# A change to a kernel

A Trainium2 kernel in raw Bass. Each change is traced through the code before it is run; then its result is given, and at the end why.

## The inputs

From the reference program:

~~~python
D_MODEL = 1024
BATCH = 1
SEQ = 512
DEPTH = 1
CHUNK = 64
N_MEM = 256
EPS = 1e-6
NEG_INF = -1e30
N_NORMS = 6
BRANCH_DIM = D_MODEL // 2
N_BRANCH = 3
HEAD_DIM = 64
A_Q_HEADS = BRANCH_DIM // HEAD_DIM
A_KV_HEADS = 2
A_GROUP = A_Q_HEADS // A_KV_HEADS
A_Q_DIM = A_Q_HEADS * HEAD_DIM
A_KV_DIM = A_KV_HEADS * HEAD_DIM
WINDOW = 128
WINDOW_CHUNKS = WINDOW // CHUNK
ATT_BLOCK = 128
SGU_CHUNK = 128
SGU_GROUPS = 4
SGU_DIM = BRANCH_DIM
SGU_GROUP_DIM = SGU_DIM // SGU_GROUPS
POOL_WINDOWS = (2, 4, 8, 16)
POOL_GROUPS = 4
POOL_DIM = BRANCH_DIM
POOL_GROUP_DIM = POOL_DIM // POOL_GROUPS
IN_SIZES = (A_Q_DIM, A_KV_DIM, A_KV_DIM, SGU_DIM, SGU_DIM, POOL_DIM, N_BRANCH * D_MODEL)
IN_DIM = A_Q_DIM + 2 * A_KV_DIM + 2 * SGU_DIM + POOL_DIM + N_BRANCH * D_MODEL
MEM_HEADS = 4
MEM_HEAD_DIM = 128
MEM_DIM = MEM_HEADS * MEM_HEAD_DIM
D_FF = 4 * D_MODEL
MLA_HEADS = 8
MLA_Q_RANK = 384
MLA_KV_RANK = 256
MLA_NOPE_DIM = 64
MLA_ROPE_DIM = 32
MLA_V_DIM = 64
FOX_HEADS = 8
def setup_inputs(seed=0):
    out = dict(first_inputs(seed))
    for name, value in second_inputs(seed + 1).items():
        if name != "x":
            out[name + "_2"] = value
    return out
def setup_inputs(seed=0):
    import zlib
    import numpy as np
    out = dict(_drawn_inputs(seed))
    spreads = {}
    factors = {'attn_sinks': 8.0,
     'b_ada_2': 8.0,
     'norm1_g_2': 8.0,
     'mla_qa_g_2': 8.0,
     'mla_kva_g_2': 8.0,
     'w_uq_2': 4.902,
     'mla_q_g_2': 8.0,
     'mla_k_g_2': 8.0,
     'fox_q_g_2': 8.0,
     'fox_k_g_2': 8.0,
     'b_f_2': 4.184,
     'norm2_g_2': 8.0}
    for name, (base, spread) in spreads.items():
        noise = np.random.default_rng([zlib.crc32(name.encode()), seed]).standard_normal(out[name].shape)
        drawn = base * np.exp(spread * noise) if base else spread * noise
        out[name] = __import__('jax').numpy.asarray(drawn.astype(out[name].dtype))
    for name, factor in factors.items():
        out[name] = (out[name] * factor).astype(out[name].dtype)
    return out
~~~

## The kernel

This version passes the check below. Parts that the changes do not touch are left out, as marked.

~~~python
import math
from contextlib import ExitStack
import numpy as np
import concourse.bass as bass
from concourse import mybir
F32 = mybir.dt.float32
U32 = mybir.dt.uint32
I32 = mybir.dt.int32
ALU = mybir.AluOpType
ACT = mybir.ActivationFunctionType
AX_X = mybir.AxisListType.X
P = 128
# ... lines 13 to 16 left out
W = TH * P
D = 1024
KB = D // P
N_MEM = 256
EPS = 1e-6
FAR = 1e30
FF_BLOCKS = 32
# ... lines 24 to 26 left out
TOPK = 16
HEADS = 8
# ... lines 29 to 79 left out
ROWS = {}
_at = 0
for _name, _n in (("sinks", 8), ("b_f", 8), ("mla_q_g", QK - 64), ("mla_k_g", QK - 64)):
    ROWS[_name] = slice(_at, _at + _n)
    _at += _n
N_ROWS = _at
# ... lines 86 to 111 left out
ON_VECTOR = 3
# ... lines 113 to 122 left out
for _h in range(HALVES):
    for _name, _n in OUTS:
# ... lines 125 to 127 left out
        _at += _n if _h else _n - EARLY_OUTS.get(_name, 0)
# ... lines 129 to 137 left out
ADDED = {(h, name): 5 * h + n + 3 for h in range(HALVES) for n, name in enumerate(("z1", "x1", "z2", "x2", "z3"))}
# ... lines 139 to 145 left out
STAGES = ("norm0", "sgu", "qkv", "band", "sp", "branch0", "branch1", "branch2", "out", "norm1", "q_mem", "mem", "o_mem",
          "norm2", "up", "down", "norm3", "cq", "lat", "fox_qk", "turn", "mla", "fturn", "fox", "o2", "h2", "pq", "end")
# ... lines 148 to 151 left out
class Steps:
    def __init__(self, eng, own):
        self.eng, self.own, self.count = eng, own, {}
    def __call__(self, ins, sem=None):
        sem = self.own if sem is None else sem
        n = self.count.get(sem.name, 0) + 1
# ... lines 158 to 164 left out
    def at(self, hf, stage, part=0.0):
# ... lines 166 to 177 left out
        last = HALF_ROWS - 1 - V_LAG
        return self.dot(V_LAG + min(i, last)) + max(i - last, 0) * self.TAIL + self.BEHIND
class Between:
    def __init__(self, work):
        self.work, self.next = work, next(work)
    def until(self, now):
        while self.next is not None and self.next <= now:
            self.next = next(self.work, None)
    def rest(self):
        while self.next is not None:
            self.next = next(self.work, None)
def attention_plan():
    plan = {}
    u = g = r = 0
    ro_prev = None
    for hf in range(HALVES):
        for kind, heads in (("band", 8), ("mem", 4), ("mla", 8), ("fox", 8)):
            units = []
            for tl in range(TH):
                t = TH * hf + tl
                for h in range(heads):
                    if kind == "band":
                        blocks = [tl, tl + 1] if t else [1]
                    elif kind == "mem":
                        blocks = [0, 1]
                    else:
                        blocks = list(range(t + 1))
                    units.append(dict(u=u, g=g, t=t, tl=tl, hf=hf, h=h, blocks=blocks, last=h == heads - 1))
                    u += 1
                g += 1
            n = len(units)
            ends = {}
            for i in range(n + 6):
                if 2 <= i <= n + 1:
                    units[i - 2]["r"] = r
                    r += 1
                if 3 <= i <= n + 2 and units[i - 3]["last"]:
                    ends[i + 2] = units[i - 3]
                if i in ends:
                    ends[i]["ro"], ends[i]["ro_prev"] = r, ro_prev
                    ro_prev = r
                    r += 1
            plan[hf, kind] = dict(units=units, heads=heads, dv=512 // heads, end=u, ends=ends)
    return plan
def build(nc, T, out):
    plan = attention_plan()
    pace = Pace()
    with ExitStack() as ctx:
# ... lines 226 to 262 left out
        merged = region(F0 + 6752, KB, W)
# ... lines 264 to 268 left out
        hid = region(F0, FF_BLOCKS, W)
        probs = region(S0, 3, 512)
        probsT = region(S0 + 1536, 2, 512)
        o_tok = region(S0 + 2560, 512)
# ... lines 273 to 309 left out
        rows = sb("rows", [P, N_ROWS])
# ... lines 311 to 327 left out
        mx, neg_m, row_sum, sink_e = [sm(2 * HEADS).rearrange("p (a b) -> p a b", a=2) for _ in range(4)]
# ... lines 329 to 361 left out
        rows_d = nc.dram_tensor("rows_d", (1, 3 * D), F32).ap()
        x2_d = nc.dram_tensor("x2_d", (P, TH, D), F32).ap()
        psum_all = ctx.enter_context(nc.psum_tensor("bank", [P, 8 * 512], F32))
        psum = [psum_all[:, i * 512:(i + 1) * 512] for i in range(8)]
        turn_bank, y_bank = psum[4], psum[6:8]
        early_bank = psum[6:8]
        o2_bank = [[psum[6], psum[7]], [psum[4], None]]
        o_bank, pt_bank, s_bank = psum[0], (psum[1], psum[2]), (psum[3], psum[5])
        rbc = psum[5][:, 0:W]
        names = ("consts_in cols_in rows_in x_in mem_in sgu_in sgu_back cnt_in ada_b_in pos_in sub_in rows_back gn2_in mem_back mla_back fox_back "
                 "vfox_back x2_back mem_saved kv_saved mla_saved rows_saved x2_saved "
                 "w_used x0_ready lin_ready lin_evacuated sq_ready sq_added rstd_ready rbc_ready h_ready mem_ready "
                 "ones_ready acc_zero sig_c x_ready silu_ready v_sq_ready vstd_ready vs_ready wsp_ready yb_ready pooled_ready "
                 "early_ready early_evacuated gates_ready q_zero prev_ready merged_ready rq_ready r4_ready hid_ready hid_squared mod_ready ada_used cqn_ready "
                 "s_ready neg_ready p_ready pt_ready pt_copied av_done o_normed sink_arg sink_exp "
# ... lines 377 to 380 left out
        S = {n: sem(n) for n in names}
# ... lines 382 to 387 left out
        def _(sp):
            w = T["w_stream"]
            done = [0]
            def weights(hf, last):
                first = done[0] - hf * len(ORDER[0])
                for c in ORDER[hf][first:last]:
                    n = done[0]
                    if n >= RING:
                        sp.wait_ge(S["w_used"], n - RING + 1)
                    sp.dma_start(ring[:, n % RING, :], w[c]).then_inc(w_landed[n % RING], 16)
                    done[0] += 1
            sp.dma_start(cols[:, :], T["cols"]).then_inc(S["cols_in"], 16)
# ... lines 400 to 405 stand in the diff
                    sp.wait_ge(S["lin_evacuated"], LIN[0]["end"])
                    sp.dma_start(region(Z0, 1024), T["sgu_rows"].to_broadcast([P, 1024])).then_inc(S["sgu_back"], 16)
                    sp.dma_start(w_pool, T["w_pool"]).then_inc(S["sgu_back"], 16)
                    sp.dma_start(w_spT, T["w_spT"]).then_inc(S["sgu_back"], 16)
                    weights(1, ORDER[1].index(FIRST_CHUNK["out"]) + RING + 1)
# ... lines 411 to 414 left out
                    weights(1, ORDER[1].index(FIRST_CHUNK["fox_v"]))
# ... lines 416 to 419 left out
                    weights(1, o2 + RING - 1)
                    sp.wait_ge(S["kv_saved"], 32)
                    mla = plan[1, "mla"]["units"]
# ... lines 423 to 425 left out
                    sp.wait_ge(S["av_done"], plan[1, "mla"]["end"])
                    sp.dma_start(v_mla[:, 0:TH, :], v_fox_d).then_inc(S["vfox_back"], 16)
                sp.wait_ge(S["av_done"], plan[hf, "fox"]["end"])
# ... lines 429 to 431 left out
                else:
                    sp.wait_ge(S["rows_saved"], 16)
                    sp.dma_start(region(F0 + 2048, 3 * D), rows_d.to_broadcast([P, 3 * D])).then_inc(S["rows_back"], 16)
                sp.dma_start(sub_keys, T["sub_keys"]).then_inc(S["sub_in"], 16)
                if hf == 0:
                    sp.wait_ge(S["lin_evacuated"], LIN[0]["o2"])
                    sp.dma_start(xT, T["xT"][1]).then_inc(S["x_in"], 16)
                weights(hf, pq + RING)
# ... lines 440 to 442 left out
                weights(hf, len(ORDER[hf]))
# ... lines 444 to 450 left out
        @block.gpsimd
        def _(gp):
            gp.memset(ones[:, :], 1.0).then_inc(S["ones_ready"], 1)
# ... lines 454 to 459 stand in the diff
            gp.dma_start(w_spT, T["w_spT"]).then_inc(S["sgu_in"], 16)
            gp.dma_start(inv_cnt[:, :, :].rearrange("p a b -> p (a b)"), T["inv_cnt"].to_broadcast([P, 4 * POOL_PAD])).then_inc(S["cnt_in"], 16)
            gp.dma_start(rows[:, :], T["rows"].to_broadcast([P, N_ROWS])).then_inc(S["rows_in"], 16)
            gp.dma_start(pos_i[:, :], T["positions"]).then_inc(S["pos_in"], 16)
            gp.wait_ge(S["acc_zero"], 1)
            gp.dma_start(mod[0:1, :, :].rearrange("p a b -> p (a b)"), T["b_ada"]).then_inc(S["ada_b_in"], 16)
            for p in range(48):
                if p >= ADA_RING:
                    gp.wait_ge(S["ada_used"], p - ADA_RING + 1)
                k, s = p // 6, p % 6
                gp.dma_start(ada_ring[:, p % ADA_RING, :], T["w_ada"][k * P:(k + 1) * P, s * D:(s + 1) * D]).then_inc(ada_landed[p % ADA_RING], 16)
            gp.wait_ge(S["lin_evacuated"], LIN[0]["cq"])
            gp.dma_start(mod[:, 0, :], T["norm2_g"].to_broadcast([P, D])).then_inc(S["gn2_in"], 16)
            gp.wait_ge(S["gain2_ready"], 1)
            gp.dma_start(rows_d, mod[0:1, 2:5, :].rearrange("p a b -> p (a b)")).then_inc(S["rows_saved"], 16)
            def gather(rows_buf, table, slot, where, landed):
                gp.indirect_dma_start(rows_buf[slot], None, table,
                                      bass.IndirectOffsetOnAxis(ap=where, axis=0)).then_inc(landed[slot], 16)
            def gather_u(n):
                t, j = n // ROWS_PER_TILE, n % ROWS_PER_TILE
                if j % TOPK == 0:
                    gp.wait_ge(S["routed"], n // TOPK + 1)
                if n == 0:
                    gp.wait_ge(S["h2_ready"], TH)
                    gp.wait_ge(S["rows_saved"], 16)
                if n >= U_BUFS:
                    before = before_in_slot(n, U_BUFS, U_MORE, U_WIDE)
                    if before is not None:
                        gp.wait_ge(S["u_used"], before + 1)
                    else:
                        gp.wait_ge(S["lin_evacuated"], LIN[1]["end"])
                gather(u_buf, T["peer_u"], u_slot(n)[0], idx[:, t % 2, j:j + 1], u_landed)
            def gather_v(n):
                k, col = n // PAIR, n % PAIR // TOPK * TOPK + group_of(n)
                if n % PAIR == 0:
                    gp.wait_ge(S["idxT_ready"], k + 1)
                if n >= V_BUFS:
                    before = before_in_slot(n, V_BUFS, V_MORE, V_WIDE)
                    if before is not None:
                        gp.wait_ge(S["v_used"], before // N_CG + 1)
                    else:
                        gp.wait_ge(S["lin_evacuated"], LIN[1]["end"])
# ... lines 502 to 514 left out
        def _(pe):
# ... lines 516 to 520 left out
            mm = pe.matmul
            EARLY, LATE, FIRST = 4.0, 5.0, 4.0
            def tick(us):
                clock[0] += us
                if experts_now[0] is not None:
                    experts_now[0].until(clock[0] - LATE)
            def fill():
                if experts_now[0] is not None:
# ... lines 529 to 540 left out
            def bank():
# ... lines 542 to 545 left out
                return psum[(lin[0] - 1) % 4]
# ... lines 547 to 549 left out
            def linear_fm(src, n_chunks, kb=KB, first_wait=None):
                for c in range(n_chunks):
                    w = take()
                    for m in range(KB // kb):
                        b = bank()
                        for k in range(kb):
                            if first_wait is not None and c == 0 and m == 0:
                                first_wait(k)
                            last = mmw(b[:, 0:W], w[:, (m * kb + k) * P:(m * kb + k + 1) * P], src[:, k, :],
                                       start=k == 0, stop=k == kb - 1)
                        results(last)
                    release[0] += 1
                    tick(3.55)
            def tok_chunks(banks, src, c0, c1, n_chunks, width, kb=KB, first_wait=None):
                for c in range(c0, c1):
                    w = take()
                    for kk in range(kb // n_chunks):
                        k = c * (kb // n_chunks) + kk
                        if first_wait is not None:
                            first_wait(k)
# ... lines 570 to 575 left out
            def linear_tok(src, n_chunks, width, kb=KB, first_wait=None):
                banks = [bank() for _ in range(TH)]
                results(tok_chunks(banks, src, 0, n_chunks, n_chunks, width, kb, first_wait), TH)
            norms = [0]
            sq_seen = [0]
            def sums_of_added(hf, name, b=None):
                b = bank() if b is None else b
                n, other = (KB, KB - 1) if name[0] == "z" else (KB // 2, 1)
# ... lines 584 to 591 left out
            def sums(nb, first=0, sq=sqT, b=None, each=1):
                b = bank() if b is None else b
                for k in range(nb):
# ... lines 595 to 597 left out
                    for t in range(TH):
                        last = mm(b[:, t:t + 1], sq[:, first + k, t * P:(t + 1) * P], ones[:, 0:1],
                                  start=k == 0 and t == 0, stop=k == nb - 1, skip_group_check=True)
                results(last)
            def spread(may_fill=False, r=rstd):
# ... lines 603 to 606 left out
                for t in range(TH):
                    last = mm(rbc[:, t * P:(t + 1) * P], r[:, t:t + 1].to_broadcast([P, P]), ident, start=True, stop=True)
# ... lines 609 to 614 left out
            def mod_row(s):
                for half in range(2):
                    b = bank()
                    results(mm(b[:, :], ones[:, :], mod[:, s, half * 512:(half + 1) * 512], start=True, stop=True))
# ... lines 619 to 634 left out
            def mod_early():
                done = 0
                pe.wait_ge(S["ada_used"], 48)
                for half in range(2):
                    mm(early_bank[half][:, :], ones[:, :], mod[:, 5, half * 512:(half + 1) * 512], start=True, stop=True)\
# ... lines 640 to 643 left out
                for j in range(2 * KB):
                    last = mm(early_bank[0][:, j:j + 1], mod[:, 0:2, :].rearrange("p a b -> p (a b)")[:, j * P:(j + 1) * P], ones[:, 0:1],
# ... lines 646 to 677 left out
                                if kk == 1 and t == tiles[-1]:
                                    release[0] += 1
                                done += 1
                                yield done
# ... lines 682 to 688 stand in the diff
                        pe.wait_ge(S["pt_copied"], r - 1)
                for i in range(n + 6):
                    if i < n:
                        x = units[i]
# ... lines 693 to 695 left out
                        b0, nk = x["blocks"][0], len(x["blocks"]) * P
                        mm(s_bank[u % 2][:, 0:nk], q_of(x), k_of(x, b0 * P, nk), start=True, stop=True).then_inc(S["s_ready"], 1)
                        if i == 1:
                            fill()
                    if 2 <= i <= n + 1:
                        x = units[i - 2]
                        u = x["u"]
                        pe.wait_ge(S["p_ready"], u + 1)
                        turned_room(x["r"])
                        for j in range(len(x["blocks"])):
                            last = pe.transpose(pt_bank[x["r"] % 2][:, j * P:(j + 1) * P], probs[:, u % 3, j * P:(j + 1) * P], ident)
                        last.then_inc(S["pt_ready"], 1)
                    if 3 <= i <= n + 2:
                        x = units[i - 3]
# ... lines 710 to 723 stand in the diff
                        last.then_inc(S["pt_ready"], 1)
                    while early is not None and early_done < by_step(total, steps, i):
                        early_done = next(early)
                    tick(each)
                pe.wait_ge(S["pt_copied"], ends[max(ends)]["ro"] + 1)
            def turn_idx(k):
# ... lines 730 to 732 left out
                for h in range(PH):
                    last = mm(turn_bank[:, h * TOPK:(h + 1) * TOPK], placed_e[:, h * P:(h + 1) * P], cst[:, CST["group"]],
# ... lines 735 to 742 left out
            def combine(b):
# ... lines 744 to 752 left out
                for half in range(2):
                    for s in range(N_CG):
                        lo = h % PH * WIDE + i * P + s * CG
                        slot, _ = v_slot(N_CG * b + s)
                        last = mm(y_bank[half][s * CG:(s + 1) * CG, :], w_wide[:, lo:lo + CG],
# ... lines 758 to 778 left out
            def dense(hf):
# ... lines 780 to 783 left out
                if hf == 0:
# ... lines 785 to 787 left out
                    tok_chunks(banks, x0T, 0, 2, 4, 512, first_wait=x0_block)
                    pe.wait_ge(S["ones_ready"], 2)
                    sums_of_added(0, "x0", b_sums)
                    results(tok_chunks(banks, x0T, 2, 4, 4, 512, first_wait=x0_block), TH)
# ... lines 792 to 794 left out
                    linear_fm(hT, 4, first_wait=h_block)
                else:
                    linear_tok(hT, 4, 512, first_wait=h_block)
                    linear_fm(hT, 4)
                if hf == 0:
                    spread()
                linear_fm(hT, 4)
                mark("qkv")
                linear_tok(hT, 1, P)
                linear_fm(hT, 5)
                h_seen[0] += KB
                mark("band")
# ... lines 807 to 809 left out
                attend(hf, "band", 2.0,
                       lambda x: q1T[:, x["h"], x["tl"] * P:(x["tl"] + 1) * P],
# ... lines 812 to 817 left out
                for g in range(4):
                    b = bank()
                    for t in range(TH):
                        last = mm(b[:, t * P:(t + 1) * P], vS[:, t, g * P:(g + 1) * P], w_spT[:, g, :], start=True, stop=True)
                    results(last)
                pe.wait_ge(S["pooled_ready"], 4 * (hf + 1))
                for g in range(4):
                    b = bank()
                    results(mm(b[:, 0:W], w_pool[:, g, :], cT[:, g, POOL_PAD:], start=True, stop=True))
                tick(4.0)
                for n, y in enumerate((yaT, uT, ycT)):
                    mark(f"branch{n}")
                    linear_fm(hT, 8 if hf or n else 8 - GATES_EARLY)
                    if n == 1:
                        pe.wait_ge(S["yb_ready"], 4 * (hf + 1))
                    if n == 2:
# ... lines 834 to 841 stand in the diff
                    pe.wait_ge(S["mem_ready"], KB)
                    linear_fm(memT, 1)
                    spread()
                    linear_fm(memT, 3)
# ... lines 846 to 849 left out
                linear_fm(hT, FIRST_OUTS, first_wait=h_block)
                sums_of_added(hf, "x1")
                norms[0] += 1
                linear_fm(hT, 2)
# ... lines 854 to 857 left out
                attend(hf, "mem", 2.2,
                       lambda x: qmT[:, x["h"], x["tl"] * P:(x["tl"] + 1) * P],
# ... lines 860 to 863 left out
                linear_fm(ymT, 4, kb=4)
# ... lines 865 to 874 left out
                mark("up")
                linear_fm(hT, FIRST_OUTS, first_wait=h_block)
                sums_of_added(hf, "x2")
                norms[0] += 1
# ... lines 879 to 890 stand in the diff
                        release[0] += 1
                        tick(3.55)
                    results(last)
                mark("norm3")
# ... lines 895 to 900 left out
                linear_fm(hT, 5, first_wait=h_block)
# ... lines 902 to 911 left out
                def linear_latent(first, nb, width):
                    ws = []
                    for half in range(2):
                        banks = [bank() for _ in range(TH)]
                        for k in range(nb):
                            if half == 0:
                                ws.append(take())
# ... lines 919 to 935 left out
                for t in range(TH):
                    for t_ in range(TH * hf + t + 1):
                        own = t_ == TH * hf + t
                        last = mm(b[:, t * HEADS:(t + 1) * HEADS], tri if own else ones[:, :], f_log[:, t_, :], start=t_ == 0, stop=own)
# ... lines 940 to 954 left out
                attend(hf, "mla", 2.6,
                       lambda x: qT[0:QK, x["h"], x["tl"] * P:(x["tl"] + 1) * P],
# ... lines 957 to 964 left out
                mark("fox")
# ... lines 966 to 968 left out
                attend(hf, "fox", 2.6,
                       lambda x: qT[0:FQK, x["h"], x["tl"] * P:(x["tl"] + 1) * P],
# ... lines 971 to 1059 left out
                for h in range(HEADS):
                    linear_fm(h2T, 2)
# ... lines 1062 to 1072 left out
        def _(ac):
            lin = [0]
            def ready(n=1, between=True):
# ... lines 1076 to 1079 left out
                return psum[(lin[0] - 1) % 4]
            def evac(dst, func=ACT.Copy, width=512, rows_=P, src=None, **kw):
                b = ready()
                s = b[0:rows_, 0:width] if src is None else src(b)
# ... lines 1084 to 1087 left out
            def squares(src_of, nb, wait=None, sq=sqT):
                for k in range(nb):
                    if wait is not None:
# ... lines 1091 to 1093 left out
            def norm_std(width, std=std, times=None):
# ... lines 1095 to 1098 left out
                if times is None:
# ... lines 1100 to 1137 left out
            def attend(hf, kind, dst, early=None):
                units, ends = plan[hf, kind]["units"], plan[hf, kind]["ends"]
                n = len(units)
                if early is not None:
                    next(early)
                for i in range(n + 6):
                    until(hf, kind, i / (n + 6))
                    if i < n:
                        x = units[i]
                        u, pr = x["u"], x["g"] % 2
                        nk = len(x["blocks"]) * P
                        ac.wait_ge(S["neg_ready"], u + 1)
                        if i >= 3:
                            ac.wait_ge(S["pt_ready"], units[i - 3]["r"] + 1)
                        ac.activation(probs[:, u % 3, 0:nk], s_bank[u % 2][:, 0:nk], ACT.Exp,
# ... lines 1153 to 1161 stand in the diff
                        nk = len(x["blocks"]) * P
                        ac.wait_ge(S["pt_ready"], x["r"] + 1)
                        if u >= 2:
                            ac.wait_ge(S["av_done"], u - 1)
                        ac.activation(probsT[:, u % 2, 0:nk], pt_bank[x["r"] % 2][:, 0:nk], ACT.Copy).then_inc(S["pt_copied"], 1)
                    if i in ends:
                        x = ends[i]
                        ac.wait_ge(S["pt_ready"], x["ro"] + 1)
                        ac.activation(dst[:, 0:4, x["tl"] * P:(x["tl"] + 1) * P],
                                      pt_bank[x["ro"] % 2][:, :].rearrange("p (a b) -> p a b", a=4), ACT.Copy).then_inc(S["pt_copied"], 1)
                    if early is not None and i:
# ... lines 1173 to 1176 left out
                assert early is None, kind
            def gate_exp(k):
                ac.wait_ge(S["gate_arg"], k + 1)
                g = gate_w[:, k % 2, :]
                ac.activation(g, g, ACT.Exp).then_inc(S["gate_exp"], 1)
# ... lines 1182 to 1208 left out
            experts_now = Between(experts())
            def until(hf, stage, part=0.0):
                if hf:
                    experts_now.until(pace.at(hf, stage, part))
# ... lines 1213 to 1220 stand in the diff
                    ac.wait_ge(S["cols_in"], 16)
                    ac.activation(silu_c, cols[:, COLS["c"]], ACT.Sigmoid).then_inc(S["sig_c"], 1)
                until(hf, "sgu")
# ... lines 1224 to 1227 left out
                for t in range(TH):
                    evac(vS[:, t, :], ACT.Gelu_apprx_tanh, **(dict(scale=rstd[:, t:t + 1]) if hf == 0 else {}))
# ... lines 1230 to 1249 left out
                until(hf, "band")
                attend(hf, "band", yaT, None if hf else gates_early())
# ... lines 1252 to 1255 left out
                for n in range(3):
                    if n == 0:
                        ac.wait_ge(S["yb_ready"], 4 * (hf + 1))
                    else:
                        ac.wait_ge(S["merged_ready"], 3 * KB * hf + KB * n)
# ... lines 1261 to 1273 left out
                def residual_pair(n, j, gain=None):
                    ac.wait_ge(S["x_ready"], KB // 2 * (3 * hf + n) + j + 1)
                    if gain is not None:
# ... lines 1277 to 1282 left out
                ac.wait_ge(S["merged_ready"], 3 * KB * (hf + 1))
# ... lines 1284 to 1318 left out
                def square_hid(k):
                    ac.wait_ge(S["lin_evacuated"], out_at(LIN[hf], "up_first", "up", k) + 1)
                    ac.activation(hid[:, k, :], hid[:, k, :], ACT.Square).then_inc(S["hid_ready"], 1)
# ... lines 1322 to 1356 left out
                ac.activation(fl_b, fl_b, ACT.Exp, scale=-1.0).then_inc(S["fl_exp"], 1)
# ... lines 1358 to 1434 left out
                if hf == 0:
                    ac.wait_ge(S["kv_saved"], 32)
                    ac.wait_ge(S["x_in"], 32)
# ... lines 1438 to 1467 left out
            for t in range(TH):
                for half in range(2):
                    ac.activation(psum[2 * t + half][:, :], h2_b[:, t, half * 512:(half + 1) * 512], ACT.Copy).then_inc(S["h2_copied"], 1)
            experts_now.rest()
        @block.vector
        def _(ve):
            st = Steps(ve, S["dve_own"])
# ... lines 1475 to 1479 left out
            def factor(sums_out, std=std, rstd=rstd, times=None):
                norms[0] += 1
                ve.wait_ge(S["lin_evacuated"], sums_out + 1)
                st(ve.reciprocal(rstd, std), None if times is not None else S["rstd_ready"])
                if times is not None:
# ... lines 1485 to 1494 left out
            def add_squares(hf, name, of):
                for k in range(KB - 1):
                    experts_now.until(pace.lin[LIN[hf][of] + k])
                    ve.wait_ge(S["sq_ready"], SQUARES[hf][name] + k + 1)
                    if k:
                        st(ve.tensor_tensor(sqT[:, 0, :], sqT[:, 0, :], sqT[:, k, :], ALU.add),
                           S["sq_added"] if k == KB - 2 else None)
            def add_pairs(hf, name):
                for j in range(KB // 2):
                    ve.wait_ge(S["sq_ready"], SQUARES[hf][name] + j + 1)
                    if j:
                        st(ve.tensor_tensor(sqT[:, 0:2, :], sqT[:, 0:2, :], sqT[:, 2 * j:2 * j + 2, :], ALU.add),
                           S["sq_added"] if j == KB // 2 - 1 else None)
            def residual(sums_out, times=None):
                spread(sums_out, times=times)
                r = rbc.unsqueeze(1).to_broadcast([P, 2, W])
                for j in range(KB // 2):
                    k2 = slice(2 * j, 2 * j + 2)
                    st(ve.tensor_tensor(zT[:, k2, :], zT[:, k2, :], r, ALU.mult))
                    st(ve.tensor_tensor(xT[:, k2, :], xT[:, k2, :], zT[:, k2, :], ALU.add), S["x_ready"])
# ... lines 1515 to 1519 left out
            def ada(a):
# ... lines 1521 to 1526 left out
                st(ve.scalar_tensor_tensor(mod[:, s, :], ada_ring[:, a % ADA_RING, :], c_now[:, 0:1], mod[:, s, :],
                                           ALU.mult, ALU.add), S["ada_used"])
            def attend(hf, kind, early=None):
# ... lines 1530 to 1536 stand in the diff
                        x = units[i]
                        u, h, pr = x["u"], x["h"], x["g"] % 2
                        nk = len(x["blocks"]) * P
                        s = s_bank[u % 2]
                        ve.wait_ge(S["s_ready"], u + 1)
                        low = neg_m[:, pr, h:h + 1]
                        causal = cst[:, CST["mask_causal"]][:, SEQ - nk:]
                        if kind == "band":
                            st(ve.tensor_tensor_reduce(out=s[:, 0:nk], in0=s[:, 0:nk], in1=cst[:, CST["mask_band"]][:, 256 - nk:256],
                                                       scale=1.0, scalar=3.0e38, op0=ALU.add, op1=ALU.min, accum_out=mx[:, pr, h:h + 1]))
                            st(ve.tensor_tensor(low, mx[:, pr, h:h + 1], rows[:, ROWS["sinks"]][:, h:h + 1], ALU.min), S["neg_ready"])
                        elif kind == "mem":
                            st(ve.tensor_reduce(low, s[:, 0:nk], axis=AX_X, op=ALU.min))
                            st(ve.tensor_tensor(low, low, r_q[:, x["tl"]:x["tl"] + 1], ALU.mult), S["neg_ready"])
# ... lines 1551 to 1571 stand in the diff
            def top16(vals, v_out, i_out):
                st(ve.max(v_out[:, 0:8], vals))
                st(ve.max_index(i_out[:, 0:8], v_out[:, 0:8], vals))
                st(ve.match_replace(vals, v_out[:, 0:8], vals, -3.0e38))
                st(ve.max(v_out[:, 8:16], vals))
                st(ve.max_index(i_out[:, 8:16], v_out[:, 8:16], vals))
            def route(n):
                t, h = n // HEADS, n % HEADS
                hf = t // TH
                hs = slice(h * TOPK, (h + 1) * TOPK)
# ... lines 1582 to 1590 left out
                st(ve.tensor_tensor(c3, top_v[:, 0:TOPK].unsqueeze(2).to_broadcast([P, TOPK, TOPK]),
                                    top_v[:, TOPK:].unsqueeze(1).to_broadcast([P, TOPK, TOPK]), ALU.add))
# ... lines 1593 to 1599 left out
                st(ve.tensor_tensor(best_hi[:, :].rearrange("p (a k) -> p a k", a=2), best_i[:, :].unsqueeze(1).to_broadcast([P, 2, TOPK]),
                                    nibble.rearrange("p (a k) -> p a k", a=2), ALU.bitwise_and))
                oh = onehot[:, :].rearrange("p (a k i) -> p a k i", a=2, i=TOPK)
                def per_entry(v):
                    return v.rearrange("p (a i) -> p a i", a=2).unsqueeze(2).to_broadcast([P, 2, TOPK, TOPK])
                st(ve.tensor_tensor(oh, best_hi[:, :].rearrange("p (a k) -> p a k", a=2).unsqueeze(3).to_broadcast([P, 2, TOPK, TOPK]),
# ... lines 1606 to 1608 left out
                st(ve.scalar_tensor_tensor(idx[:, t % 2, hs], e_f[:, 0:TOPK], float(N_KEYS), e_f[:, TOPK:], ALU.mult, ALU.add), S["routed"])
            def place_each(v):
                return v.rearrange("p (h s) -> p h s", h=PH).unsqueeze(2).to_broadcast([P, PH, GT, TOPK])
            place_b = place.unsqueeze(1).unsqueeze(3).to_broadcast([P, PH, GT, TOPK])
            def spread_out(v):
                return v.rearrange("p (h a s) -> p h a s", h=PH, a=GT)
            def gather_lists(k):
# ... lines 1616 to 1620 left out
                st(ve.tensor_tensor(gate_w[:, k % 2, :].rearrange("p (h s) -> p h s", h=PH), b3,
                                    b3[:, :, 0:1].to_broadcast([P, PH, TOPK]), ALU.subtract), S["gate_arg"])
# ... lines 1623 to 1627 left out
            def dot(n):
# ... lines 1629 to 1635 left out
                st(ve.tensor_tensor_reduce(out=u_buf[slot], in0=h2, in1=u_buf[slot], scale=1.0,
                                           scalar=0.0, op0=ALU.mult, op1=ALU.add, accum_out=dots[:, n // PAIR % 2, j:j + 1]), S["u_used"])
            def weigh(k):
# ... lines 1639 to 1641 left out
                st(ve.reciprocal(gsum, gsum))
                st(ve.tensor_tensor(g3, g3, gsum.unsqueeze(2).to_broadcast([P, PH, TOPK]), ALU.mult))
# ... lines 1644 to 1648 left out
            def finish(t):
                ve.wait_ge(S["v_used"], CG * (t + 1))
                for half in range(2):
                    hs = slice(half * 512, (half + 1) * 512)
                    st(ve.tensor_tensor(h2_of(t)[:, hs], y_bank[half][:, :], gate2[:, hs], ALU.mult),
                       S["y_freed"] if half else None)
            def add_back(t):
# ... lines 1656 to 1658 left out
                st(ve.tensor_tensor(x, x, h2_of(t), ALU.add), S["y_ready"])
# ... lines 1660 to 1705 left out
            def dense(hf):
# ... lines 1707 to 1710 left out
                if hf == 0:
                    ve.wait_ge(S["cols_in"], 16)
                    ve.wait_ge(S["x_in"], 16)
# ... lines 1714 to 1776 left out
                    st(ve.tensor_scalar(rows[:, ROWS["sinks"]], rows[:, ROWS["sinks"]], -1.0, None, ALU.mult))
# ... lines 1778 to 1796 left out
                            st(ve.tensor_tensor(merged[:, k, :], gates[:, k, :], sqT[:, k, :], ALU.mult), S["merged_ready"])
                        else:
                            st(ve.tensor_tensor(sqT[:, k, :], gates[:, k, :], sqT[:, k, :], ALU.mult))
                            st(ve.tensor_tensor(merged[:, k, :], merged[:, k, :], sqT[:, k, :], ALU.add), S["merged_ready"])
# ... lines 1801 to 1823 left out
                    st(ve.tensor_tensor(hid[:, k, :], hid[:, k, :], hid[:, k, :], ALU.mult), S["hid_squared"])
# ... lines 1825 to 1940 left out
                for half in range(2):
                    hs = slice(half * 512, (half + 1) * 512)
# ... lines 1943 to 1953 left out
                if hf == 0:
                    ve.wait_ge(S["x_in"], 32)
# ... lines 1956 to 1961 left out
def _chunks_fm(w, kb=KB):
    K, N = w.shape
    blocks = w.reshape(K // P, P, N // P, P).transpose(2, 1, 0, 3)
    blocks = blocks.reshape(N // P, P, K)
# ... lines 1966 to 1969 left out
def _chunks_tok(w, pad=0):
    K, N = w.shape
# ... lines 1972 to 1979 left out
def lay_out(i):
# ... lines 1981 to 2011 left out
    rows = np.concatenate([g("attn_sinks")[0], g("b_f_2"), g("mla_q_g_2")[64:], g("mla_k_g_2")[64:]])[None]
    r, c = np.arange(P)[:, None], np.arange(256)[None]
    qc, kc = r // 64 + 2, c // 64
    band = np.where((kc <= qc) & (kc >= qc - 2), 0.0, FAR)
# ... lines 2016 to 2047 left out
~~~

## The check

Each version is built for the chip and then run in the instruction-level simulator with its race detector on. The run must end, and the outputs must be finite and agree with the reference within bounds. A version can fail by a data race, a semaphore race, a deadlock, NaN or inf, wrong values, a read of memory that it has not written, or a refusal by the build. The simulator fills memory that was never written with NaN and refuses most reads of bytes that still belong to an earlier tile. The race detector takes semaphore waits and drains, with what follows from them, as order. Queue order serves between TensorE's matmuls and transposes, except in the row-tile case below; on another engine it does not order a compute instruction's write after an earlier compute instruction's read, whatever the distance. It also counts as data races, when nothing orders them, two engines on one PSUM bank and 32-partition quadrant, reads included; two matmuls from different row tiles of one tiling mode into one bank and quadrant; and two Pool instructions in which different Q7 cores both read or both write the same 16 partitions, the cores being counted from each operand's start partition. A wait on an engine's compute instruction covers its earlier compute instructions. Most reads of SBUF or PSUM bytes last written under another tensor's name are refused, padding included.

## Change 1, to the kernel above

~~~diff
--- before.py
+++ after.py
@@ -400,6 +400,8 @@
             for hf in range(HALVES):
                 o2, pq = (ORDER[hf].index(FIRST_CHUNK[name]) for name in ("o2", "pq"))
                 if hf == 0:
+                    weights(0, 1)
+                    sp.wait_ge(S["x_in"], 16)
                     weights(0, o2 + 4 + RING)
                 else:
                     weights(1, 4)
@@ -454,6 +456,7 @@
             gp.memset(eps[:, :], EPS).then_inc(S["ones_ready"], 1)
             gp.memset(w_wide[:, :], 0.0).then_inc(S["wide_zero"], 1)
             gp.memset(region(U0, 6 * D), 0.0).then_inc(S["acc_zero"], 1)
+            gp.wait_ge(S["x_in"], 16)
             gp.dma_start(memT, T["memT"]).then_inc(S["mem_in"], 16)
             gp.dma_start(region(Z0, 1024), T["sgu_rows"].to_broadcast([P, 1024])).then_inc(S["sgu_in"], 16)
             gp.dma_start(w_pool, T["w_pool"]).then_inc(S["sgu_in"], 16)
@@ -682,7 +685,7 @@
             def attend(hf, kind, each, q_of, k_of, v_of, early=None, total=0, steps=1):
                 early_done = 0
                 units, dv, ends = plan[hf, kind]["units"], plan[hf, kind]["dv"], plan[hf, kind]["ends"]
-                n = len(units)
+                n, half_of = len(units), plan[hf, kind]["heads"] // 2
                 pe.wait_ge(S["lin_evacuated"], lin[0])
                 def turned_room(r):
                     if r >= 2:
@@ -710,14 +713,16 @@
                         u, g = x["u"], x["g"]
                         pe.wait_ge(S["pt_copied"], x["r"] + 1)
                         if x["h"] == 0 and g >= 1:
-                            pe.wait_ge(S["o_normed"], g)
+                            pe.wait_ge(S["o_normed"], 2 * g - 1)
+                        if x["h"] == half_of and g >= 1:
+                            pe.wait_ge(S["o_normed"], 2 * g)
                         for j, kb_ in enumerate(x["blocks"]):
                             last = mm(o_bank[:, x["h"] * dv:(x["h"] + 1) * dv], probsT[:, u % 2, j * P:(j + 1) * P],
                                       v_of(x, kb_), start=j == 0, stop=j == len(x["blocks"]) - 1)
                         last.then_inc(S["av_done"], 1)
                     if i in ends:
                         x = ends[i]
-                        pe.wait_ge(S["o_normed"], x["g"] + 1)
+                        pe.wait_ge(S["o_normed"], 2 * x["g"] + 2)
                         turned_room(x["ro"])
                         for j in range(4):
                             last = pe.transpose(pt_bank[x["ro"] % 2][:, j * P:(j + 1) * P], o_tok[:, j * P:(j + 1) * P], ident)
@@ -834,8 +839,9 @@
                         pe.wait_ge(S["lin_evacuated"], LIN[hf]["pooled"] + 4)
                     linear_fm(y, 4, kb=4)
                 mark("out")
-                pe.wait_ge(S["merged_ready"], 3 * KB * (hf + 1))
-                linear_fm(merged, 8)
+                def merged_block(k):
+                    pe.wait_ge(S["merged_ready"], 3 * KB * hf + 2 * KB + k + 1)
+                linear_fm(merged, 8, first_wait=merged_block)
                 mark("norm1")
                 if hf == 0:
                     sums_of_added(hf, "z1")
@@ -879,12 +885,15 @@
                 linear_fm(hT, 32 - FIRST_OUTS)
                 h_seen[0] += KB
                 mark("down")
-                pe.wait_ge(S["hid_ready"], (FF_BLOCKS - ON_VECTOR) * (hf + 1))
-                pe.wait_ge(S["hid_squared"], ON_VECTOR * (hf + 1))
+                on_scalar = FF_BLOCKS - ON_VECTOR
                 for m in range(KB):
                     b = bank()
                     for q in range(4):
                         w = take()
+                        if m == 0:
+                            pe.wait_ge(S["hid_ready"], on_scalar * hf + min(KB * (q + 1), on_scalar))
+                            if q == 3:
+                                pe.wait_ge(S["hid_squared"], ON_VECTOR * (hf + 1))
                         for k in range(KB):
                             last = mmw(b[:, 0:W], w[:, k * P:(k + 1) * P], hid[:, q * KB + k, :],
                                        start=q == 0 and k == 0, stop=q == 3 and k == KB - 1)
@@ -1153,9 +1162,10 @@
                                       scale=neg_r[:, x["tl"]:x["tl"] + 1] if kind == "mem" else -1.0,
                                       bias=neg_m[:, pr, x["h"]:x["h"] + 1],
                                       accum_out=row_sum[:, pr, x["h"]:x["h"] + 1]).then_inc(S["p_ready"], 1)
-                        if kind == "band" and x["last"]:
-                            ac.wait_ge(S["sink_arg"], x["t"] + 1)
-                            ac.activation(sink_e[:, pr, :], sink_e[:, pr, :], ACT.Exp).then_inc(S["sink_exp"], 1)
+                        if kind == "band" and x["h"] % 4 == 3:
+                            ac.wait_ge(S["sink_arg"], 2 * x["t"] + x["h"] // 4 + 1)
+                            four = slice(x["h"] - 3, x["h"] + 1)
+                            ac.activation(sink_e[:, pr, four], sink_e[:, pr, four], ACT.Exp).then_inc(S["sink_exp"], 1)
                     if 2 <= i <= n + 1:
                         x = units[i - 2]
                         u = x["u"]
@@ -1213,8 +1223,8 @@
             def dense(hf):
                 if hf == 0:
                     ac.dma_start(xT, T["xT"][0]).then_inc(S["x_in"], 16)
+                    ac.wait_ge(S["x_in"], 16)
                     ac.dma_start(cst[:, :], T["cst"]).then_inc(S["consts_in"], 16)
-                    ac.wait_ge(S["x_in"], 16)
                     square_pairs(xT)
                     ac.wait_ge(S["ones_ready"], 2)
                     norm_std(D)
@@ -1530,7 +1540,8 @@
                 units, heads, ends = plan[hf, kind]["units"], plan[hf, kind]["heads"], plan[hf, kind]["ends"]
                 dv = 512 // heads
                 n = len(units)
-                ends = {i - 1: x for i, x in ends.items()}
+                ro_prev = {x["g"]: x["ro_prev"] for x in ends.values()}
+                normed = {i + 4: x for i, x in enumerate(units) if x["h"] % (heads // 2) == heads // 2 - 1}
                 for i in range(n + 5):
                     until(hf, kind, i / (n + 6))
                     if i < n:
@@ -1551,21 +1562,22 @@
                         else:
                             st(ve.tensor_tensor_reduce(out=s[:, 0:nk], in0=s[:, 0:nk], in1=causal, scale=1.0, scalar=3.0e38,
                                                        op0=ALU.add, op1=ALU.min, accum_out=low), S["neg_ready"])
-                        if x["last"] and kind == "band":
-                            st(ve.tensor_tensor(sink_e[:, pr, :], neg_m[:, pr, :], rows[:, ROWS["sinks"]], ALU.subtract), S["sink_arg"])
-                    if i in ends:
-                        x = ends[i]
-                        g, pr = x["g"], x["g"] % 2
+                        if h % 4 == 3 and kind == "band":
+                            four = slice(h - 3, h + 1)
+                            st(ve.tensor_tensor(sink_e[:, pr, four], neg_m[:, pr, four], rows[:, ROWS["sinks"]][:, four], ALU.subtract), S["sink_arg"])
+                    if i in normed:
+                        x = normed[i]
+                        pr, hs = x["g"] % 2, slice(0, heads // 2) if x["h"] < heads // 2 else slice(heads // 2, heads)
                         ve.wait_ge(S["av_done"], x["u"] + 1)
                         if kind == "band":
-                            ve.wait_ge(S["sink_exp"], x["t"] + 1)
-                            st(ve.tensor_tensor(row_sum[:, pr, :], row_sum[:, pr, :], sink_e[:, pr, :], ALU.add))
-                        st(ve.reciprocal(row_sum[:, pr, 0:heads], row_sum[:, pr, 0:heads]))
-                        if x["ro_prev"] is not None:
-                            ve.wait_ge(S["pt_ready"], x["ro_prev"] + 1)
-                        st(ve.tensor_tensor(o_tok.rearrange("p (h d) -> p h d", h=heads),
-                                            o_bank[:, :].rearrange("p (h d) -> p h d", h=heads),
-                                            row_sum[:, pr, 0:heads].unsqueeze(2).to_broadcast([P, heads, dv]), ALU.mult), S["o_normed"])
+                            ve.wait_ge(S["sink_exp"], 2 * x["t"] + x["h"] // 4 + 1)
+                            st(ve.tensor_tensor(row_sum[:, pr, hs], row_sum[:, pr, hs], sink_e[:, pr, hs], ALU.add))
+                        st(ve.reciprocal(row_sum[:, pr, hs], row_sum[:, pr, hs]))
+                        if hs.start == 0 and ro_prev[x["g"]] is not None:
+                            ve.wait_ge(S["pt_ready"], ro_prev[x["g"]] + 1)
+                        st(ve.tensor_tensor(o_tok.rearrange("p (h d) -> p h d", h=heads)[:, hs, :],
+                                            o_bank[:, :].rearrange("p (h d) -> p h d", h=heads)[:, hs, :],
+                                            row_sum[:, pr, hs].unsqueeze(2).to_broadcast([P, heads // 2, dv]), ALU.mult), S["o_normed"])
                     if early is not None:
                         next(early, None)
                 assert early is None or next(early, None) is None
~~~

### Trace

**Step 1. The hunks in order.**
1. SP: `weights(0, 1)`, then a wait on `x_in` at 16, before the rest of the weight stream. Touches `ring`, `w_landed`, `x_in`.
2. Pool: a wait on `x_in` at 16 before the `memT` DMA and those after it.
3. PE `attend`: `half_of` is added.
4. PE `attend`: `o_normed` counts two per group. The waits are `2 * g - 1` at head 0, `2 * g` at head `half_of`, `2 * g + 2` before the o transposes. Touches `o_bank` = `psum[0]` and `o_tok`.
5. PE `out`: a per-block wait on `merged_ready`.
6. PE `down`: waits on `hid_ready` and `hid_squared` move into m == 0, per q.
7. ACT: the `sink_e` exp in fours; `sink_arg` and `sink_exp` count two per tile.
8. ACT: the `cst` DMA is issued after the `x_in` wait.
9. DVE: `normed` replaces `ends`, with two keys per group.
10. DVE: `sink_arg` and the normalise are done by half of the heads.

**Step 2. Hunks 1, 2 and 8: can the start deadlock?** `ac.dma_start(xT, T["xT"][0]).then_inc(S["x_in"], 16)` precedes every new wait on ACT, and nothing printed holds it. SP, Pool and ACT are then released when the DMA completes. The call `weights(0, 1)` sends ORDER[0][0:1] and leaves done = 1. The next call takes `first = done[0] - 0` = 1, so no chunk is lost or repeated. Could another increment fill the 16? The second one on `x_in` comes from SP after its own wait on 16 and after `lin_evacuated` reaches `LIN[0]["o2"]`, so the first DMA has fully landed by then. The `cst` DMA is only later. It closes.

**Step 3. Hunk 5: the merged count.** The DVE increments `merged_ready` once per block, 24 per half. For hf = 0, k = 0 the wait is 17, the first block of the third branch; for k = 7 it is 24. For hf = 1 the range is 41 to 48. In `linear_fm` `first_wait` runs for c == 0 and every k, so the later chunks are covered. `merged_ready` is raised by the instruction that writes the block, so blocks in order match the count. It closes.

**Step 4. Hunk 6: hid.** `on_scalar` = 29, and the waits are 8, 16, 24, 29, then `hid_squared` 3, each plus its hf base. These cover blocks 0-7, 8-15, 16-23, 24-31 if ACT squares in block order and the vector's three lie in the last eight. The lines which choose the vector's blocks are left out, so this stays open.

**Step 5. Hunks 7 and 10: sink counts.** Band has 8 heads, so h = 3 and h = 7 raise `sink_arg`. For tile 0 ACT waits 1 and 2; for tile 3, 7 and 8. The DVE waits `2 * x["t"] + x["h"] // 4 + 1` on `sink_exp`, the same numbers. The slice `four` for h = 7 is 4 to 7, and `neg_m` for those heads was written before. On ACT, `row_sum` of head 4 is another column than the half in use. It closes.

**Step 6. Hunk 9: o_normed and deadlock.** Group 0 raises 1 after its first half and 2 after the second; group g gives 2g + 1 and 2g + 2. The transposes' wait of 2g + 2 is right. Take mem, heads = 4, with a group's last unit at index L: the DVE normalises the second half at trip L + 4, the PE transposes at trip L + 5, and the DVE's next first half comes at trip L + 6 and waits `ro_prev`. No printed wait turns back. The largest key of `normed` is n - 1 + 4 = n + 3, below n + 5. `o_tok` is protected: the first half waits `ro_prev`, and the second follows it on the DVE.

**Step 7. Hunk 4 against hunk 10: who owns `psum[0]` while a half is read?** `o_bank` is `psum[0]`, one 2 KiB bank, all 128 partitions. The DVE reads `o_bank[:, :]...[:, hs, :]` and the PE writes `o_bank[:, x["h"] * dv:(x["h"] + 1) * dv]`. The columns are disjoint, but the Trainium skill's PSUM page says a collision goes by bank and quadrant, whatever the columns.

Band, hf 0, group 0, dv = 64. The DVE's normalise of heads 0-3 comes at trip i = 7 and waits `av_done` at 4. The PE's product for unit 3 comes at its trip 6; unit 4 (h == `half_of`) follows at trip 7. For g = 0 the added waits are skipped by `g >= 1`. Does anything else hold unit 4? It waits `pt_copied` for `r` of unit 4, which needs `p_ready` 5, which needs `neg_ready` 5, raised by the DVE at trip 4. The DVE reads the bank only at trip 7. So units 4, 5, 6 and 7 all need only `neg_ready` up to 8, which the DVE gives at trip 7 before the normalise. None of these waits on the normalise, and the normalise waits only for unit 3.

So the PE writes columns 256-511 of the bank while the DVE may be reading columns 0-255, with no order between them.

**Step 8. Do the waits of later groups repair it?** In group 1 at h = 4 the PE waits `o_normed` at 2, the second half of group 0. Ordering against group 1's own first half would need 3. At h = 0 of group 1 the wait is 1, while the second half of group 0, raised as 2, may still be in its read at trip 11. Unit 8's product needs `neg_ready` 9, given at trip 8. So each group has the overlap twice. The old code waited for `o_normed` at g before head 0, after one read of the finished bank, so this order was removed by the change.

**Step 9. Weighing.** The waits protect bytes but not the bank. The unordered pair, the matmul of unit 4 against the DVE's multiply out of `psum[0]`, occurs in the first band group in every run, and the detector counts it as a data race. Values would agree by column, and no deadlock appears. The hid order is open and comes later. The forecast is a PSUM bank race in the first attention.

Verdict before the run: it fails with a data race (chance of passing: 4 in 100).

### Result

The version failed with a data race.

~~~text
PsumBankConflict: PSUM bank conflict (core 0): DVE READ(bank) and the earlier PE WRITE(bank) both use PSUM bank 0, partitions 0-31, and nothing orders them: the earlier instruction is PE instruction #185 and engine DVE is only synchronized with PE instructions through #183.
Prior Instruction I-5356 :  PE Matmult wait:S[pt_copied]>=5 out=[dt.float32@bank_set+256:[[4096, 128], [1, 64]]] in=[dt.float32@main_set+16608:[[34880, 128], [1, 64]], dt.float32@main_set+7744:[[34880, 128], [1, 128]]] start_tensor_calc=True stop_tensor_calc=True tile_size=(128, 128) tile_position=(0, 0)  update:S[av_done]++1
Current Instruction I-14710 : DVE TensorTensor wait:S[dve_own]>=41 out=[dt.float32@main_set+8768:[[34880, 128], [1, 256]]] in=[dt.float32@bank_set:[[4096, 128], [1, 256]], dt.float32@small_set+49:[[708, 128], [1, 4], [0, 64]]] op=AluOpType.mult  update:S[o_normed]++1
~~~

## Trying a fix

Steps 7 and 8 found this. PE #185, offset 256 with `pt_copied` at 5, is unit 4's product; I-14710 reads columns 0-255 of bank 0. Head `half_of` must await its own group's first read, 2g + 1, and head 0 the previous group's second, 2g.

~~~diff
--- before.py
+++ after.py
@@ -714,7 +714,7 @@
                         pe.wait_ge(S["pt_copied"], x["r"] + 1)
                         if x["h"] == 0 and g >= 1:
-                            pe.wait_ge(S["o_normed"], 2 * g - 1)
-                        if x["h"] == half_of and g >= 1:
                             pe.wait_ge(S["o_normed"], 2 * g)
+                        if x["h"] == half_of:
+                            pe.wait_ge(S["o_normed"], 2 * g + 1)
                         for j, kb_ in enumerate(x["blocks"]):
                             last = mm(o_bank[:, x["h"] * dv:(x["h"] + 1) * dv], probsT[:, u % 2, j * P:(j + 1) * P],
~~~

Every product into `psum[0]` now follows the last read of the bank. The new risk is a deadlock: at trip 7 unit 4 waits for the vector's trip 7, which needs `s_ready` 8, given earlier in the PE's trip 7, and `av_done` 4 from trip 6. For mem both sides meet at trip L + 6, after the transposes of L + 5. That closes; the left-out expert work and the open hid order remain the main doubts. Chance of passing: 77 in 100.

The patched version passed the check.

The run confirms that the pair and whatever it hid are gone, and that no deadlock comes of the waits; the patched version was not run on a chip. It cures the fault with the order the bank needs and keeps the halves. Given up is the overlap of a half's read with the next half's products, in both directions. The open hid order met no objection, but no run tested that hunk alone.

## Why change 1 failed

A PSUM accumulator is owned by bank and 32-partition quadrant, as the PSUM page has it, so disjoint columns do not separate a reader from a writer. Before the change one read of `o_bank` followed the group's last unit, and `pe.wait_ge(S["o_normed"], g)` at head 0 held the next group. A chip would be harmed whenever the two overlap in time (not run): the page reports an error and wrong data in the reader.

The trace in hindsight. The verdict before the run was right. Step 7 decided it, and its pair is the one in the message.

Step 7 is false in "units 4, 5, 6 and 7 all need only `neg_ready` up to 8" and in "None of these waits on the normalise". ACT copies unit 6 at its trip 8, behind an exp that waits for `neg_ready` at 9, and the DVE raises 9 at trip 8, after the normalise of trip 7. So units 6 and 7 are ordered after that read, and only units 4 and 5 are not; the columns that step 7 gives as 256-511 are 256-383. Unit 4 itself needs `neg_ready` 7 by the same order on ACT, which still comes before the read.

Step 8 is false in "each group has the overlap twice": a last group of an `attend` has one, since no product follows its second half before the transposes wait `2 * x["g"] + 2`. The 3 that step 8 asks for at head 4 of group 1 is what the patched version waits for.

Step 9's "Values would agree by column" does not hold on a chip where the two overlap in time: the PSUM page says colliding readers mostly get wrong data.

Step 4 rested on left-out lines. The patched version keeps those `hid_ready` and `hid_squared` waits, as it does the start and `merged_ready` waits, and the check has no objection to them.

To carry over. When a read of a PSUM accumulator is split so that it starts before the other columns are finished, check the order between the engines by bank and 32-partition quadrant, the first group included, and not by column.
